# A change to a kernel

A Trainium2 kernel in raw Bass. Each change is traced through the code before it is run; then its result is given, and at the end why.

## The inputs

From the reference program:

~~~python
D_MODEL = 1024
BATCH = 1
SEQ = 512
DEPTH = 1
HEAD_DIM = 64
D_MIX = D_MODEL
N_HEADS_A = (D_MIX // 2) // HEAD_DIM
N_KV_A = 2
N_HEADS_B = (D_MIX // 2) // HEAD_DIM
DILATED_CONFIGS = ((128, 1), (512, 4), (2048, 16))
Q_BLOCK = 128
GRID_W = 64
ROPE_THETA = 10000.0
D_FF = 2816
EPS = 1e-6
NEG_INF = -1e30
A_Q = N_HEADS_A * HEAD_DIM
A_KV = N_KV_A * HEAD_DIM
B_QKV = N_HEADS_B * HEAD_DIM
QKV_COLS = A_Q + 2 * A_KV + 3 * B_QKV
QKV_SPLITS = (A_Q, A_Q + A_KV, A_Q + 2 * A_KV, A_Q + 2 * A_KV + B_QKV, A_Q + 2 * A_KV + 2 * B_QKV)
DEPTH_2 = 2
A_HEADS = 4
A_QK_DIM = 64
A_V_DIM = 2 * A_QK_DIM
A_QK_COLS = A_HEADS * 2 * A_QK_DIM
A_WIDTH = A_HEADS * A_V_DIM
ROPE_THETA_2 = 500000.0
ROPE_DIM = A_QK_DIM // 4
NEG_INF_2 = -1e30
C_WIDTH = 512
CONV_WIDTH = 3
R_HEADS = 4
R_QK_DIM = 64
R_V_DIM = 2 * R_QK_DIM
R_QK_COLS = R_HEADS * R_QK_DIM
R_WIDTH = R_HEADS * R_V_DIM
R_CHUNK = 128
RET_THETA = 10000.0
N_BRANCH = 3
BRANCH_WIDTH = 512
IN_COLS = sum(SPLIT_SIZES)
def setup_inputs(seed=0):
    out = dict(first_inputs(seed))
    for name, value in second_inputs(seed + 1).items():
        if name != "x":
            out[name + "_2"] = value
    return out
def setup_inputs(seed=0):
    import zlib
    import numpy as np
    out = dict(_drawn_inputs(seed))
    spreads = {}
    factors = {'ffn1_post_g': 3.504,
     'mix_post_g': 3.168,
     'q_norm_g': 6.005,
     'k_norm_g': 5.891,
     'ffn2_pre_g': 5.113,
     'ffn2_post_g': 6.965,
     'norm_g_2': 6.168,
     'attn_lambda_2': 2.84,
     'attn_subln_g_2': 200.0,
     'final_norm_g_2': 158.902}
    for name, (base, spread) in spreads.items():
        noise = np.random.default_rng([zlib.crc32(name.encode()), seed]).standard_normal(out[name].shape)
        drawn = base * np.exp(spread * noise) if base else spread * noise
        out[name] = __import__('jax').numpy.asarray(drawn.astype(out[name].dtype))
    for name, factor in factors.items():
        out[name] = (out[name] * factor).astype(out[name].dtype)
    return out
~~~

## The kernel

This version passes the check below. Parts that the changes do not touch are left out, as marked.

~~~python
import math
from contextlib import ExitStack
import numpy as np
import concourse.bass as bass
from concourse import mybir
ALU = mybir.AluOpType
ACT = mybir.ActivationFunctionType
AX = mybir.AxisListType
F32 = mybir.dt.float32
F32R = mybir.dt.float32r
BF16 = mybir.dt.bfloat16
P = 128
SEQ = 512
NC = SEQ // P
D = 1024
KD = D // P
FF = 2816
KF = FF // P
HD = 64
EPS = 1e-6
RING = 6
LEAD = 4
TAIL = 4
SLAB = 1024
# ... lines 25 to 34 left out
S_FFN = [0, N_IN + N_DOWN + N_QKV + N_OUT]
# ... lines 36 to 85 left out
def slab_slots():
    beside = {S_QKV: RING + 2, S_FFN[1]: RING, S_LAYER0: RING + 2, S_LAYER0 + N_LAYER: RING + 2}
    slot_of, turn_of, freed_by, users = [], [], [], [[] for _ in range(RING + 4)]
    for s in range(N_SLABS):
        first = next((b for b in beside if s in (b + 2, b + 3)), None)
# ... lines 91 to 101 left out
def build(nc, x, ffn1_pre_g, ffn1_post_g, ffn1_w_gate, ffn1_w_up, ffn1_w_down, mix_pre_g, mix_post_g,
# ... lines 103 to 105 left out
    with ExitStack() as ctx:
# ... lines 107 to 119 left out
        x_tok = put("x_tok", [NC, D])
# ... lines 121 to 126 left out
        raw_slots = [w_raw[:, i, :] for i in range(RING)]
        lo_slots = [w_lo[:, i, :] for i in range(RING)]
        hi_slots = [w_hi[:, i, :] for i in range(RING)]
        gains_at = place[0]
        g_pre = put("g_pre", [D])
# ... lines 132 to 139 left out
        xn = put("xn", [2, D])
# ... lines 141 to 145 left out
        def on(name, shape, kb, dtype=F32):
# ... lines 147 to 227 left out
        for i, off in enumerate((48, 64, 0, 8)):
            spot = area + 1024 * off
            raw_slots.append(at(f"x_raw{i}", [SLAB], F32, spot)[:, :])
            lo_slots.append(at(f"x_lo{i}", [SLAB], F32R, spot)[:, :])
            hi_slots.append(at(f"x_hi{i}", [SLAB], F32R, spot + 4 * SLAB)[:, :])
        bank = [ctx.enter_context(nc.psum_tensor(f"bank{i}", [P, SEQ], F32)) for i in range(8)]
        def f32(t):
            return t.bitcast(F32)
# ... lines 236 to 239 left out
        ss_x, root_x, inv_x = (col(123), col(124)), (col(125), col(126)), (col(5), col(6))
# ... lines 241 to 255 left out
            return col(114 + 2 * par + comp, n)
        sub_a = stat[:, 8:56]
        def sem(name):
            return ctx.enter_context(nc.semaphore(name))
# ... lines 260 to 265 stand in the diff
        tabs1_in, tabs2_in = sem("tabs1_in"), sem("tabs2_in")
        swap_in, swap_ready, count_in = sem("swap_in"), sem("swap_ready"), sem("count_in")
        decay_in = sem("decay_in")
        ident_ready = sem("ident_ready")
# ... lines 270 to 275 left out
        x_half, inv_ready, xn_half = sem("x_half"), sem("inv_ready"), sem("xn_half")
        rtx_done = sem("rtx_done")
        xn_ready = sem("xn_ready")
        tr_done = sem("tr_done")
        xth_done, xtl_done = sem("xth_done"), sem("xtl_done")
        tg_done = sem("tg_done")
        act_step, dve_step, pool_step = sem("act_step"), sem("dve_step"), sem("pool_step")
        out_done = sem("out_done")
# ... lines 284 to 318 left out
        slot_of, turn_of, freed_by = slab_slots()
# ... lines 320 to 356 left out
        def _(sp):
            def load(s, shape, src):
                if freed_by[s] > 0:
                    sp.wait_ge(w_used, freed_by[s])
                if s in (S_OUT1 + 4, S_OUT1 + 5):
                    sp.wait_ge(pv_done, STEPS // 2)
                dst = raw_slots[slot_of[s]][:, 0:shape[0] * shape[1]].rearrange("p (k n) -> p k n", k=shape[0])
                sp.dma_start(dst, src).then_inc(raw_in[slot_of[s]], 16)
            def gain(dst, src, done):
                sp.dma_start(dst[:, :], src.broadcast_to([P, D])).then_inc(done, 16)
# ... lines 367 to 386 left out
            def load_x(c):
                sp.dma_start(x_tok[:, c, :], x_v[:, c, :]).then_inc(x_in[c], 16)
# ... lines 389 to 391 left out
            def first_between(i):
                if i in (1, 2):
                    load_x(1 + i)
                if i == 5:
                    gain(g_post, ffn1_post_g, post_in)
                    sp.wait_ge(xn_ready, 4)
# ... lines 398 to 401 left out
            for g, (c0, width) in enumerate(QKV_GROUPS):
# ... lines 403 to 406 left out
                if g == 1:
                    sp.wait_ge(w_used, S_QKV)
                    sp.dma_start(rope1_sb[:, :, :], rope1).then_inc(tabs1_in, 16)
                    sp.dma_start(qk_gain[:, 0, :], q_norm_g.broadcast_to([P, HD])).then_inc(tabs1_in, 16)
                    sp.dma_start(qk_gain[:, 1, :], k_norm_g.broadcast_to([P, HD])).then_inc(tabs1_in, 16)
            for j in range(UNITS):
# ... lines 413 to 415 left out
                if j == 1:
                    sp.dma_start(swap_sb[:, :], swap).then_inc(swap_in, 16)
                    sp.dma_start(cos_t[:, :], rope_t[:, 0, :]).then_inc(swap_in, 16)
                    sp.dma_start(sin_t[:, :], rope_t[:, 1, :]).then_inc(swap_in, 16)
                    sp.dma_start(log_cnt[:, :, :], log_count).then_inc(count_in, 16)
            s = S_OUT1
            for half in range(2):
                for kp in range(KD // 2):
                    if s == S_OUT1 + 6:
                        sp.wait_ge(mx_done, 2 * STEPS)
# ... lines 426 to 429 left out
            def second_between(i):
                if i == 5:
                    sp.wait_ge(xn_ready, 12)
# ... lines 433 to 435 left out
            for l in range(LAYERS):
                s = layer_start(l)
                wi, wb = tiles(w_in_2[l]), w_branch_2[l]
                for g, c0 in enumerate((AQ, AK, AV, AZ, RQK, RZ, RV)):
# ... lines 440 to 445 left out
                    if g == 1:
                        sp.wait_ge(w_used, layer_start(l))
                        sp.wait_ge(xtl_done, 8 * (4 + l))
                        sp.dma_start(rope2_sb[:, :, :], rope2).then_inc(tabs2_in, 16)
                        sp.dma_start(tri_sb[:, :], tri).then_inc(tabs2_in, 16)
                        sp.dma_start(sub_g[:, :], attn_subln_g_2[l:l + 1, :].broadcast_to([P, P]))\
                            .then_inc(tabs2_in, 16)
                        sp.dma_start(lam_in[:, :], attn_lambda_2[l:l + 1].rearrange("o a b -> o (a b)")
                                     .broadcast_to([P, 4 * HD])).then_inc(tabs2_in, 16)
                        sp.dma_start(conv_w[:, :, :], conv_w_2[l]).then_inc(tabs2_in, 16)
                        sp.dma_start(decay_sb[:, :, :], decay).then_inc(decay_in, 16)
# ... lines 457 to 460 left out
                for jj in range(4):
                    for b in range(3):
                        for jh in range(2):
                            c0 = GATE + b * D + (2 * jj + jh) * P
# ... lines 465 to 468 left out
                    if jj == 0:
                        sp.wait_ge(r_a_done, 16 * (l + 1))
                        gain(g_pre, norm_g_2[1:2, :] if l == 0 else final_norm_g_2.rearrange("(o d) -> o d", o=1),
                             pre_in)
                out_loads(s, w_out_2[l])
            out_v = out.rearrange("o (c p) d -> p (o c) d", p=P)
            for c in range(NC):
                sp.wait_ge(xn_ready, 20 + c + 1)
                sl = slice(0, D) if c < NC - 1 else slice(512, D)
# ... lines 478 to 484 stand in the diff
        def _(pool):
            pool.memset(ident[:, :], 0.0).then_inc(pool_step, 1)
            pool.wait_ge(pool_step, 1)
            pool.affine_select(out=ident[:, :], in_=ident[:, :], compare_op=ALU.not_equal, fill=1.0, base=0,
                               pattern=[[-1, P]], channel_multiplier=1).then_inc(ident_ready, 1)
            def lows(a, b):
                for s in range(a, b):
                    pool.wait_ge(hi_ready, s + 1)
                    i = slot_of[s]
                    pool.tensor_tensor(lo_slots[i], raw_slots[i], f32(hi_slots[i]), ALU.subtract).then_inc(lo_ready, 1)
# ... lines 495 to 500 left out
            def out_low(pair):
                hi, lo = head_out(pair)
                pool.wait_ge(ohi_done, pair + 1)
                pool.tensor_tensor(lo, o_sum[:, pair % 2, :], f32(hi), ALU.subtract).then_inc(olo_done, 1)
            def normalise(k):
                pool.wait_ge(rd_done, k + 1)
                for e in range(2):
                    p = probs_of(k)[:, e, :]
                    pool.tensor_scalar(p, p, inv_sum(k, e), 1.0, ALU.mult, ALU.mult).then_inc(pn_done, 1)
            def unit_sum(j):
                pool.wait_ge(us_done, j + 1)
                pool.tensor_tensor(u_sum[:, :], u_cos[j][:, :], u_sin[:, :], ALU.add)\
                    .then_inc(un_done, 1)
            def unit_low(j):
# ... lines 515 to 522 stand in the diff
                if k % 4 == 2 and k >= 6:
                    out_low((k - 6) // 4)
                if k % 3 == 2 and 0 <= k // 3 < UNITS:
                    unit_sum(k // 3)
                if k % 3 == 0 and 1 <= k // 3 <= UNITS:
                    unit_low(k // 3 - 1)
                if k % 3 == 1 and k > 0:
                    lows(done, slabs_cast(k))
                    done = slabs_cast(k)
            for l in range(LAYERS):
                upto = layer_start(l) + N_PROJ_A + LEAD
                lows(done, upto)
                for i in range(16):
# ... lines 536 to 539 left out
                    pool.tensor_scalar(p, p, factor2(n % 2), 1.0, ALU.mult, ALU.mult).then_inc(pw_done, 1)
                    lows(upto + i, upto + i + 1)
                done = upto + 16
                conv = layer_start(l) + N_PROJ_A + N_PROJ_B
                for h in range(4):
                    upto = conv + 16 + h + h // 2
                    lows(done, upto)
                    done = upto
                    pool.wait_ge(rqh_done, 4 * l + h + 1)
                    pool.tensor_tensor(sq_lo[:, :], r_sq[:, :], f32(sq_hi[:, :]), ALU.subtract).then_inc(rql_done, 1)
            lows(done, N_SLABS)
        @block.scalar
        def _(act):
# ... lines 553 to 557 left out
            cast = [0]
            def highs(upto):
                for s in range(cast[0], min(upto, N_SLABS)):
                    i = slot_of[s]
                    act.wait_ge(raw_in[i], 16 * (turn_of[s] + 1))
                    act.activation(hi_slots[i], raw_slots[i], ACT.Copy).then_inc(hi_ready, 1)
                    cast[0] = s + 1
            def norm_f(b, c):
# ... lines 566 to 570 left out
                link(act.activation(junk[:, 512:D], bank[c][:, :], ACT.Square, accum_out=ss_b))
                link(act.activation(ss_f, ss_b, ACT.Identity, bias=m * EPS, scale=m / D))
                act.activation(root_f[c % 2], ss_a, ACT.Sqrt, bias=ss_f, scale=m / D).then_inc(rtf_done, 1)
            def norm_x(b, c):
                if b == 0:
                    act.wait_ge(x_in[c], 16)
                else:
                    act.wait_ge(x_done, 4 * (b - 1) + c + 1)
                if c >= 2 or b >= 1:
# ... lines 580 to 587 stand in the diff
            def boundary(b):
                first = norm_f if b in (1, 2, 3) else (lambda b, c: None)
                s = stage_end(b)
                highs(s + 2)
                first(b, 0)
                if b == 2:
                    highs(s + 4)
# ... lines 595 to 597 left out
                    take_high(b, 0)
                    norm_f(b, 2)
                    take_high(b, 1)
# ... lines 601 to 603 left out
                    take_high(b, 2)
                    take_high(b, 3)
                    return
                norm_x(b, 0)
                highs(s + 4)
                if b == 5:
                    norm_x(b, 1)
                    act.wait_ge(x_half, 1)
                    link(act.activation(junk[:, 0:512], x_tok[:, 3, 0:512], ACT.Square, accum_out=ss_a))
                    act.activation(ss_f, ss_a, ACT.Identity, bias=EPS, scale=1.0 / D)
                    norm_x(b, 2)
                    act.wait_ge(x_done, 24 - 4)
                    act.wait_ge(xn_ready, 22)
# ... lines 617 to 623 stand in the diff
                        first(b, c + 1)
                    if b < 5:
                        take_high(b, c)
                    if c + 1 < NC:
                        norm_x(b, c + 1)
            def ffn(n):
                s0, f0 = S_FFN[n], KF * n
                def hidden_high(f):
                    act.wait_ge(h_done, f0 + 1 + f)
                    act.activation(h_hi[:, f, :], h_raw[:, f % 2, :], ACT.Copy).then_inc(hhi_done, 1)
                for f in range(KF):
                    act.wait_ge(w_used, s0 + 2 * f + 1)
# ... lines 636 to 639 left out
                    highs(s0 + 2 * f + LEAD + 1)
                    if f >= 1:
                        hidden_high(f - 1)
                    highs(s0 + 2 * f + LEAD + 2)
                hidden_high(KF - 1)
                highs(s0 + N_IN + N_DOWN)
            act.wait_ge(ident_ready, 1)
# ... lines 647 to 655 stand in the diff
            norm_x(0, 3)
            take_high(0, 2)
            take_high(0, 3)
            ffn(0)
            boundary(1)
            s = S_QKV
            highs(s + 6)
            for c in range(NC):
# ... lines 664 to 670 left out
                act.activation(qa_tok[:, c, :], bank[c][:, :], ACT.Copy).then_inc(qsq_done, 1)
                highs(s + 6 + min(c, 2))
                act.wait_ge(qss_done, c + 1)
                act.activation(q_root[:, 8 * c:8 * c + 8], q_ss[:, 8 * c:8 * c + 8], ACT.Sqrt, bias=EPS, scale=1.0 / HD)\
                    .then_inc(qrt_done, 1)
            def take_turned(u):
                src, (hi, _), is_q = unit(u)
                act.wait_ge(qt_done, u + 1)
                act.activation(hi, src[:, :], ACT.Copy, scale=0.125 if is_q else 1.0).then_inc(qkh_done, 1)
            for c in range(NC):
# ... lines 681 to 684 left out
                act.activation(kv_tok[:, c, :], bank[4 + c][:, 0:256], ACT.Copy).then_inc(kv_evac, 1)
            act.wait_ge(kv_evac, NC)
            act.activation(k_sq[:, :, :], kv_tok[:, :, 0:P], ACT.Square).then_inc(ksq_done, 1)
            highs(s + 9)
            act.activation(va_hilo[:, :, :, 0:HD], kv_tok[:, :, P:2 * P].rearrange("p c (h d) -> p c h d", h=2),
                           ACT.Copy).then_inc(vhi_done, 1)
            act.wait_ge(kss_done, 1)
            act.activation(k_root, k_ss, ACT.Sqrt, bias=EPS, scale=1.0 / HD).then_inc(krt_done, 1)
            act.wait_ge(swap_in, 48)
            act.activation(swap_r[:, :], swap_sb[:, :], ACT.Copy).then_inc(swap_ready, 1)
# ... lines 695 to 700 left out
            for c in range(NC):
# ... lines 702 to 705 left out
                act.activation(vb_hilo[c // 2][:, c % 2, :, 0:HD], bank[c][:, :].rearrange("p (h d) -> p h d", h=8),
                               ACT.Copy).then_inc(vhi_done, 1)
# ... lines 708 to 723 left out
            def unit_raw(j):
# ... lines 725 to 727 left out
                act.activation(u_hi[:, :], bank[0][:, :], ACT.Copy).then_inc(uh_done, 1)
            def unit_high(j):
                act.wait_ge(un_done, j + 1)
                act.activation(unit_home(j)[:, 0, :], u_sum[:, :], ACT.Copy).then_inc(unh_done, 1)
            def low_rows(v):
# ... lines 733 to 735 left out
                act.activation(o_low[0:HD, :], bank[7][HD:P, :], ACT.Copy).then_inc(olow_done, 1)
            def out_high(pair):
                act.wait_ge(osum_done, 2 * pair + 2)
                act.activation(head_out(pair)[0], o_sum[:, pair % 2, :], ACT.Copy).then_inc(ohi_done, 1)
# ... lines 740 to 760 left out
            for l in range(LAYERS):
# ... lines 762 to 765 left out
                def evacuate(g, dst):
                    for c in range(NC):
                        wait_group_chunk(act, l, g, c)
                        act.activation(dst(c), bank[4 * (g == 1) + c][:, :], ACT.Copy).then_inc(pj_evac, 1)
                def pair_high(t):
# ... lines 771 to 774 left out
                    act.activation(k_hi, kb, ACT.Copy).then_inc(t2h_done, 1)
                highs(s + 6)
                for c in range(NC):
# ... lines 778 to 781 left out
                    act.activation(qk2[:, c, 0:512], bank[c][:, :], ACT.Copy).then_inc(pj_evac, 1)
# ... lines 783 to 805 left out
                for i in range(18):
# ... lines 807 to 820 left out
                    if i == 16:
                        act.wait_ge(w_used, conv + 1)
                        act.activation(cc_sb[:, :], bank[4][:, :], ACT.Copy).then_inc(cc_done, 1)
                    if 1 <= i <= 16:
# ... lines 825 to 827 left out
                        act.activation(pt2_hi[:, m % 2, 0:w], bank[6][:, 0:w], ACT.Copy).then_inc(p2h_done, 1)
# ... lines 829 to 838 left out
                def root(sub):
                    act.activation(sub[:, 16:32], sub[:, 0:16], ACT.Sqrt, bias=EPS, scale=1.0 / P).then_inc(sub_rt, 1)
                def branch_high(c):
                    act.wait_ge(bt_done, 4 * l + c + 1)
                    act.activation(ba_hi[:, :, cols(c)], bank[4][:, :].rearrange("p (k n) -> p k n", k=4),
                                   ACT.Copy).then_inc(bth_done, 1)
                def retained_high(h):
                    act.wait_ge(br_ready, 8 * l + 4 + h + 1)
                    act.activation(br_hi[:, h, :], r_out[:, h, :], ACT.Copy).then_inc(bth_done, 1)
                def out_squares(h):
# ... lines 849 to 853 left out
                    act.activation(sq_hi[:, :], r_sq[:, :], ACT.Copy).then_inc(rqh_done, 1)
# ... lines 855 to 864 left out
                for i in range(16):
# ... lines 866 to 873 left out
                    act.activation(pt2_hi[:, n % 2, 0:w], ret_a[:, n % 2, 0:w], ACT.Copy).then_inc(r_h_done, 1)
# ... lines 875 to 878 left out
                    if i < 15 and kind == 0:
                        act.wait_ge(w_used, conv + i + 2)
                        act.wait_ge(u_done, 4 * l + t)
                        act.activation(cc_sb[:, :], bank[4][:, :], ACT.Copy).then_inc(cc_done, 1)
                    if kind == 0:
                        act.wait_ge(y_done, 4 * l + t)
                        act.activation(c_hi[:, t - 1, :], y_sb[:, :], ACT.Copy).then_inc(ch_done, 1)
# ... lines 886 to 904 left out
                for nn in range(12):
# ... lines 906 to 913 left out
                    if nn % 3 == 2:
                        for jh in range(2):
                            k = 2 * (nn // 3) + jh
                            act.wait_ge(ms_done, 8 * l + k + 1)
                            act.activation(m_hi(k), m_sum[:, jh, :], ACT.Copy).then_inc(mh_done, 1)
# ... lines 919 to 921 left out
        def _(dve):
# ... lines 923 to 927 left out
            def scaled(b, c):
# ... lines 929 to 933 left out
                for half, bk in enumerate((bank[4 + c], bank[c])):
                    sl = cols(half, 512)
                    ins = dve.scalar_tensor_tensor(out=xn[:, c % 2, sl], in0=bk[:, :], scalar=inv_f[c % 2],
                                                   in1=g_post[:, sl], op0=ALU.mult, op1=ALU.mult)
                link(ins)
            def added(c):
                dve.tensor_tensor(x_tok[:, c, :], x_tok[:, c, :], xn[:, c % 2, :], ALU.add).then_inc(x_done, 1)
            def new_x(b, c):
# ... lines 942 to 944 left out
                elif b >= 4:
                    wait_chunk_sums(dve, b, c)
                    for half, bk in enumerate((bank[4 + c], bank[c])):
                        sl = cols(half, 512)
                        ins = dve.tensor_tensor(x_tok[:, c, sl], bk[:, :], x_tok[:, c, sl], ALU.add)
                    ins.then_inc(x_done, 1)
            def normed(b, c):
                dve.wait_ge(rtx_done, 4 * b + c + 1)
                link(dve.reciprocal(inv_x[c % 2], root_x[c % 2]))
                if c == 0:
                    dve.wait_ge(pre_in, 16 * (b + 1))
                if b in (0, 4) and c >= 2:
# ... lines 957 to 966 stand in the diff
                                            f32(xt_hi[:, ks, cols(c)]), ALU.subtract).then_inc(xtl_done, 1)
            def boundary(b):
                if b == 2:
                    new_x(b, 0)
# ... lines 971 to 973 left out
                    take_low(b, 0)
                    scaled(b, 2)
                    take_low(b, 1)
# ... lines 977 to 980 left out
                    take_low(b, 2)
                    take_low(b, 3)
# ... lines 983 to 985 left out
                if b == 5:
# ... lines 987 to 989 left out
                    dve.tensor_tensor(x_tok[:, 3, 0:512], bank[7][:, :], x_tok[:, 3, 0:512], ALU.add).then_inc(x_half, 1)
# ... lines 991 to 993 left out
                    dve.tensor_tensor(xn[:, 1, 0:512], x_tok[:, 3, 0:512], g_pre[:, 0:512], ALU.mult)
                    wait_chunk_sums(dve, b, 3)
                    dve.tensor_tensor(x_tok[:, 3, 512:D], bank[3][:, :], x_tok[:, 3, 512:D], ALU.add).then_inc(x_done, 1)
                    dve.wait_ge(rtx_done, 24)
                    dve.reciprocal(inv_x[1], root_x[1]).then_inc(inv_ready, 1)
                    dve.wait_ge(inv_ready, 1)
                    dve.scalar_tensor_tensor(out=xn[:, 1, 512:D], in0=x_tok[:, 3, 512:D], scalar=inv_x[1],
                                             in1=g_pre[:, 512:D], op0=ALU.mult, op1=ALU.mult).then_inc(xn_ready, 1)
                    return
                for c in range(NC):
                    if c + 1 < NC:
                        new_x(b, c + 1)
                    if b < 5:
                        take_low(b, c)
                    if c + 1 < NC:
                        normed(b, c + 1)
            def ffn(n):
                s0, f0 = S_FFN[n], KF * n
                def hidden_low(f):
                    dve.wait_ge(hhi_done, f0 + 1 + f)
                    dve.tensor_tensor(h_lo[:, f, :], h_raw[:, f % 2, :], f32(h_hi[:, f, :]), ALU.subtract)\
                        .then_inc(hlo_done, 1)
                for f in range(KF):
                    dve.wait_ge(w_used, s0 + 2 * f + 2)
# ... lines 1018 to 1021 left out
                    dve.tensor_tensor(h_raw[:, f % 2, :], bank[gate_up_banks(f)[1]][:, :], act_gate[:, f % 2, :],
                                      ALU.mult).then_inc(h_done, 1)
                    if f >= 1:
                        hidden_low(f - 1)
                hidden_low(KF - 1)
# ... lines 1027 to 1032 stand in the diff
            boundary(1)
            def rotate(src, dst, blocks, half, cos, sin, heads, tmp_cos=t_cos, tmp_sin=t_sin):
                n = heads * blocks * 2 * half
                tc = tmp_cos[:, 0:n].rearrange("p (h d) -> p h d", h=heads)
                dve.tensor_tensor(tc, src, cos.unsqueeze(1).to_broadcast([P, heads, blocks * 2 * half]), ALU.mult)
# ... lines 1038 to 1040 left out
                for t in range(2):
                    ins = dve.tensor_tensor(ts[:, :, :, t, :], xs[:, :, :, 1 - t, :],
                                            sn[:, :, t, :].unsqueeze(1).to_broadcast([P, heads, blocks, half]),
                                            ALU.mult)
# ... lines 1045 to 1053 left out
            def normal_rope(c, src, n, inv, tab, tok, dsts):
                link(dve.tensor_tensor(tok, src, inv.unsqueeze(2).to_broadcast([P, n, HD]), ALU.mult))
                return rotate(tok, dsts, 2, 16, axial[:, tab, 0, c, :], axial[:, tab, 1, c, :], n)
            for c in range(NC):
                dve.wait_ge(qsq_done, c + 1)
                square_sums(q_sq[:, c % 2, :], 8, q_ss[:, 8 * c:8 * c + 8]).then_inc(qss_done, 1)
                if c == 0:
                    dve.wait_ge(tabs1_in, 48)
                    for i in range(2):
                        cos, sin = rope1_sb[:, :, 0:HD], rope1_sb[:, :, HD:2 * HD]
                        dve.tensor_tensor(axial[:, i, 0, :, :], cos,
                                          qk_gain[:, i, :].unsqueeze(1).to_broadcast([P, NC, HD]), ALU.mult)
# ... lines 1066 to 1089 left out
            dve.tensor_tensor(va_hilo[:, :, :, HD:P], kv_tok[:, :, P:2 * P].rearrange("p c (h d) -> p c h d", h=2),
                              f32(va_hilo[:, :, :, 0:HD]), ALU.subtract).then_inc(vlo_done, 1)
# ... lines 1092 to 1101 left out
            for c in range(NC):
                dve.wait_ge(vhi_done, c + 2)
                v = vb_hilo[c // 2][:, c % 2, :, :]
                dve.tensor_tensor(v[:, :, HD:P], bank[c][:, :].rearrange("p (h d) -> p h d", h=8),
                                  f32(v[:, :, 0:HD]), ALU.subtract).then_inc(vlo_done, 1)
            def row_maximum(k, e):
# ... lines 1108 to 1119 left out
                if e == 1:
                    link(ins)
                    dve.tensor_scalar(neg_max(k, 0, 2), row_max(k, 0, 2), -1.0, None, ALU.mult).then_inc(mx_done, 2)
# ... lines 1123 to 1125 left out
            def probs_low(k, e):
                v, j = divmod(k, 2)
                dve.wait_ge(pth_done, 2 * k + e + 1)
                dve.tensor_tensor(pt_lo[:, v % 2, e, :, cols(j)],
                                  turned_t_bank(e)[:, :].rearrange("p (j q) -> p j q", j=NC),
                                  f32(pt_hi[:, v % 2, e, :, cols(j)]), ALU.subtract).then_inc(ptl_done, 1)
            def unit_cos(j):
# ... lines 1133 to 1136 left out
                dve.tensor_tensor(u_cos[j][:, :], bank[0][:, :], cos_t[:, :], ALU.mult).then_inc(uc_done, 1)
            def unit_sin(j):
                dve.wait_ge(ur_done, j + 1)
                dve.tensor_tensor(u_sin[:, :], bank[0][:, :], sin_t[:, :], ALU.mult).then_inc(us_done, 1)
# ... lines 1141 to 1169 left out
            for l in range(LAYERS):
# ... lines 1171 to 1197 left out
                def pair_low2(t):
# ... lines 1199 to 1202 left out
                    dve.tensor_tensor(k_lo, kb, f32(k_hi), ALU.subtract).then_inc(t2l_done, 1)
                def value_low(hi, lo, first):
                    for c in range(NC):
                        dve.wait_ge(pj_evac, first + c + 1)
                        dve.tensor_tensor(lo[:, c, :], bank[c][:, :], f32(hi[:, c, :]), ALU.subtract)\
                            .then_inc(v2lo_done, 1)
                def map_maxima(i):
# ... lines 1210 to 1221 left out
                    dve.tensor_scalar(neg_max2(par, 0, 2), max2, -1.0, None, ALU.mult).then_inc(nm2_done, 1)
# ... lines 1223 to 1225 left out
                for c in range(NC):
                    dve.wait_ge(pj_evac, pj + 8 + c + 1)
                    dve.tensor_tensor(va_pair[:, c, :, P:2 * P], bank[c][:, :].rearrange("p (h d) -> p h d", h=4),
                                      f32(va_pair[:, c, :, 0:P]), ALU.subtract).then_inc(v2lo_done, 1)
# ... lines 1230 to 1236 left out
                for i in range(17):
# ... lines 1238 to 1240 left out
                    if i < 16:
# ... lines 1242 to 1247 left out
                        dve.tensor_tensor(factor2(par, 1), factor2(par, 1), neg_lam, ALU.mult).then_inc(c2_done, 1)
# ... lines 1249 to 1256 left out
                        dve.scalar_tensor_tensor(out=p2[:, 2 * par, 0:w], in0=p2[:, 2 * par + 1, 0:w],
                                                 scalar=factor2(par, 1), in1=p2[:, 2 * par, 0:w],
                                                 op0=ALU.mult, op1=ALU.add).then_inc(w2_done, 1)
                        if i == 15:
                            value_low(vr_hi, vr_lo, pj + 24)
                    if i >= 1:
# ... lines 1263 to 1265 left out
                        dve.tensor_tensor(pt2_lo[:, m % 2, 0:w], bank[6][:, 0:w], f32(pt2_hi[:, m % 2, 0:w]),
                                          ALU.subtract).then_inc(p2l_done, 1)
# ... lines 1268 to 1272 left out
                def branch_low(c):
                    dve.wait_ge(bth_done, 8 * l + c + 1)
                    dve.tensor_tensor(ba_lo[:, :, cols(c)], bank[4][:, :].rearrange("p (k n) -> p k n", k=4),
                                      f32(ba_hi[:, :, cols(c)]), ALU.subtract).then_inc(btl_done, 1)
# ... lines 1277 to 1280 left out
                def normed_out(h):
# ... lines 1282 to 1284 left out
                    dve.tensor_tensor(r_out[:, h, :], r_out[:, h, :], rz[:, h, :], ALU.mult).then_inc(br_ready, 1)
# ... lines 1286 to 1294 left out
                for i in range(16):
# ... lines 1296 to 1307 left out
                    if kind == 1:
                        dve.wait_ge(cc_done, 4 * l + t + 1)
                        dve.wait_ge(w_used, layer_start(l) + N_PROJ_A + N_PROJ_B + i + 2)
                        dve.tensor_tensor(u_sb[:, 2:SEQ + 2], bank[5][:, :], cc_sb[:, :], ALU.mult).then_inc(u_done, 1)
# ... lines 1312 to 1320 left out
                    if kind == 3:
                        dve.wait_ge(w_used, layer_start(l) + N_PROJ_A + N_PROJ_B + i + 2)
                        dve.tensor_tensor(y_sb[:, :], bank[5][:, :], y_sb[:, :], ALU.mult).then_inc(yb_done, 1)
                        dve.wait_ge(yb_done, 4 * l + t + 1)
                        dve.wait_ge(cz_done, 4 * l + t + 1)
                        dve.tensor_tensor(y_sb[:, :], y_sb[:, :], cz_sb[:, :], ALU.mult).then_inc(y_done, 1)
# ... lines 1327 to 1331 left out
                    dve.tensor_tensor(pt2_lo[:, n % 2, 0:w], ret_a[:, n % 2, 0:w], f32(pt2_hi[:, n % 2, 0:w]),
                                      ALU.subtract).then_inc(r_l_done, 1)
# ... lines 1334 to 1340 left out
                    if 4 <= i < 8:
                        c = i - 4
                        dve.wait_ge(z_done, 8 * l + c + 1)
                        dve.tensor_tensor(o2[:, c, :], o2[:, c, :], az[:, c, :], ALU.mult).then_inc(br_ready, 1)
# ... lines 1345 to 1348 left out
                for nn in range(12):
# ... lines 1350 to 1359 left out
                    for jh in range(2):
                        dve.wait_ge(gs_done, 2 * n + jh + 1)
                        src, g = bank[b4 + 2 + jh][:, :], gate_sb[:, jh, :]
                        if b == 0:
# ... lines 1364 to 1366 left out
                            dve.tensor_tensor(m_sum[:, jh, :], src, g, ALU.mult).then_inc(gm_done, 1)
                        else:
                            dve.tensor_tensor(m_tmp[:, :], src, g, ALU.mult).then_inc(gm_done, 1)
# ... lines 1370 to 1376 left out
                    if b == 2:
                        for jh in range(2):
                            k = 2 * jj + jh
                            dve.wait_ge(mh_done, 8 * l + k + 1)
                            dve.tensor_tensor(m_lo(k), m_sum[:, jh, :], f32(m_hi(k)), ALU.subtract)\
# ... lines 1382 to 1384 left out
        def _(pe):
            def transposes(dst, src):
                for k, blk in enumerate(src):
                    ins = pe.matmul(dst[:, cols(k)], blk, ident[:, :], is_transpose=True)
                return ins
            def three(out_ap, a, b, first, last):
                (ah, al), (bh, bl) = a, b
                pe.matmul(out_ap, ah, bh, start=first, stop=False)
# ... lines 1393 to 1399 stand in the diff
                             for w in (hi_slots[i], lo_slots[i]))
            def x_part(k, c=None):
                sl = slice(0, SEQ) if c is None else cols(c)
                return xt_hi[:, k, sl], xt_lo[:, k, sl]
            def feature_tile(s, dst):
                ready(s)
# ... lines 1406 to 1408 left out
            def half_tile(s, dst, half):
                if half == 0:
                    ready(s)
# ... lines 1412 to 1415 left out
            def token_group(s, banks, width=512):
                nk = 2 * 512 // width
                for k0 in range(0, KD, nk):
                    ready(s)
# ... lines 1420 to 1426 left out
            def chunk_group(s, b):
                for c in range(NC):
                    for q in range(4):
                        if q in (0, 2):
                            pe.wait_ge(xtl_done, 2 * (4 * b + c) + q // 2 + 1)
                        if c == 0:
                            ready(s + q)
# ... lines 1434 to 1437 left out
                            ins.then_inc(w_used, 1)
                    if c < NC - 1:
                        ins.then_inc(tg_done, 1)
                    if c < 2:
# ... lines 1442 to 1449 stand in the diff
                    banks = bank[4:8] if half == 0 else bank[0:4]
                    for kp in range(n_k // 2):
                        if half == 1 and kp == n_k // 2 - TAIL:
                            break
                        if half == 0:
                            part_ready(2 * kp + 2)
                        ready(s)
                        for k in range(2):
                            for c in range(NC):
                                if half == 0 and made(kp, c):
                                    continue
# ... lines 1461 to 1466 left out
                for c in range(NC):
                    for q in range(TAIL):
                        kp = n_k // 2 - TAIL + q
                        if c == 0:
                            ready(s + q)
# ... lines 1472 to 1478 left out
                    if c < NC - 1:
                        ins.then_inc(acc_done, 1)
                    if b < 5 and c >= 2 and b != 2:
                        turn_chunk(b, c - 2)
# ... lines 1483 to 1495 stand in the diff
                        if half == 1:
                            ins.then_inc(w_used, 1)
                        elif q in (1, 2):
                            turn_chunk(b, 1 + q)
                for f in range(2, KF):
# ... lines 1501 to 1503 left out
                    elif f > 3:
                        pe.wait_ge(silu_done, f0 + f - 1)
                    feature_tile(s0 + 2 * f, bank[gate][:, :])
                    if f > 3:
                        pe.wait_ge(h_done, f0 + f - 1)
                    feature_tile(s0 + 2 * f + 1, bank[up][:, :])
# ... lines 1510 to 1514 left out
                out_product(s0 + N_IN, 1 + 2 * n, KF, lambda k, c: (h_hi[:, k, cols(c)], h_lo[:, k, cols(c)]),
                            hidden_ready)
            def keep_busy(n):
                for _ in range(n):
                    pe.matmul(bank[7][:, 0:P], ident[:, :], ident[:, :], is_transpose=True)
            pe.wait_ge(ident_ready, 1)
            keep_busy(36)
# ... lines 1522 to 1528 stand in the diff
            for q in range(2):
                ready(s + 4 + q)
                for c in range(NC):
                    for k in range(4):
# ... lines 1533 to 1536 left out
                    elif q == 1:
# ... lines 1538 to 1540 left out
            def value_slab(q):
                ready(s + 6 + q)
                for c in range(NC):
# ... lines 1544 to 1550 left out
                    elif q == 3:
# ... lines 1552 to 1875 left out
~~~

## The check

Each version is built for the chip and then run in the instruction-level simulator with its race detector on. The run must end, and the outputs must be finite and agree with the reference within bounds. A version can fail by a data race, a semaphore race, a deadlock, NaN or inf, wrong values, a read of memory that it has not written, or a refusal by the build. The simulator fills memory that was never written with NaN and refuses most reads of bytes that still belong to an earlier tile.

## Change 1, to the kernel above

~~~diff
--- before.py
+++ after.py
@@ -260,6 +260,7 @@
         raw_in = [sem(f"raw_in{i}") for i in range(RING + 4)]
         hi_ready = sem("hi_ready")
         lo_ready = sem("lo_ready")
+        first_hi, first_lo, second_lo, xn_first = sem("first_hi"), sem("first_lo"), sem("second_lo"), sem("xn_first")
         w_used = sem("w_used")
         x_in = [sem(f"x_in{c}") for c in range(NC)]
         pre_in, post_in = sem("pre_in"), sem("post_in")
@@ -478,7 +479,7 @@
                 sp.dma_start(out_v[:, c, sl], xn[:, c % 2, sl]).then_inc(out_done, 16)
                 if c == 1:
                     sp.wait_ge(out_done, 32)
-            sp.wait_ge(xn_half, 1)
+            sp.wait_ge(xn_first, 1)
             sp.dma_start(out_v[:, NC - 1, 0:512], xn[:, 1, 0:512]).then_inc(out_done, 16)
             sp.wait_ge(out_done, 16 * (NC + 1))
         @block.gpsimd
@@ -515,8 +516,14 @@
                 pool.wait_ge(unh_done, j + 1)
                 hi, lo = unit_home(j)[:, 0, :], unit_home(j)[:, 1, :]
                 pool.tensor_tensor(lo, u_sum[:, :], f32(hi), ALU.subtract).then_inc(unl_done, 1)
+            pool.wait_ge(first_hi, 1)
+            pool.tensor_tensor(lo_slots[0][:, 0:512], raw_slots[0][:, 0:512], f32(hi_slots[0][:, 0:512]),
+                               ALU.subtract).then_inc(first_lo, 1)
+            pool.wait_ge(hi_ready, 1)
+            pool.tensor_tensor(lo_slots[0][:, 512:SLAB], raw_slots[0][:, 512:SLAB], f32(hi_slots[0][:, 512:SLAB]),
+                               ALU.subtract).then_inc(lo_ready, 1)
             done = slabs_cast(-2)
-            lows(0, done)
+            lows(2, done)
             for k in range(-1, STEPS + 3):
                 if k + 1 < STEPS:
                     normalise(k + 1)
@@ -580,8 +587,9 @@
                     act.wait_ge(xn_ready, 4 * b + c - 1)
                 link(act.activation(junk[:, :], x_tok[:, c, :], ACT.Square, accum_out=ss_x[c % 2]))
                 act.activation(root_x[c % 2], ss_x[c % 2], ACT.Sqrt, bias=EPS, scale=1.0 / D).then_inc(rtx_done, 1)
-            def take_high(b, c):
-                for half, bk in enumerate((bank[c], bank[4 + c])):
+            def take_high(b, c, halves=(0, 1)):
+                for half in halves:
+                    bk = bank[4 * half + c]
                     act.wait_ge(tr_done, 2 * (4 * b + c) + half + 1)
                     act.activation(xt_hi[:, 4 * half:4 * half + 4, cols(c)],
                                          bk[:, :].rearrange("p (k n) -> p k n", k=4), ACT.Copy).then_inc(xth_done, 1)
@@ -617,7 +625,7 @@
                     link(act.activation(junk[:, 512:D], x_tok[:, 3, 512:D], ACT.Square, accum_out=ss_b))
                     act.activation(root_x[1], ss_b, ACT.Sqrt, bias=ss_f, scale=1.0 / D).then_inc(rtx_done, 1)
                     act.wait_ge(inv_ready, 1)
-                    act.activation(xn[:, 1, 0:512], xn[:, 1, 0:512], ACT.Copy, scale=inv_x[1]).then_inc(xn_half, 1)
+                    act.activation(xn[:, 1, 0:512], xn[:, 1, 0:512], ACT.Copy, scale=inv_x[1]).then_inc(xn_first, 1)
                     return
                 for c in range(NC):
                     if c + 1 < NC:
@@ -647,9 +655,13 @@
             act.activation(root_x[0], ident[:, 0:1], ACT.Sqrt)
             norm_x(0, 0)
             norm_x(0, 1)
-            highs(1)
             take_high(0, 0)
-            take_high(0, 1)
+            act.wait_ge(raw_in[slot_of[0]], 16)
+            act.activation(hi_slots[0][:, 0:512], raw_slots[0][:, 0:512], ACT.Copy).then_inc(first_hi, 1)
+            take_high(0, 1, (0,))
+            act.activation(hi_slots[0][:, 512:SLAB], raw_slots[0][:, 512:SLAB], ACT.Copy).then_inc(hi_ready, 1)
+            cast[0] = 1
+            take_high(0, 1, (1,))
             highs(3)
             norm_x(0, 2)
             highs(4)
@@ -957,10 +969,17 @@
                     dve.wait_ge(tr_done, 2 * (4 * b + c - 1))
                 if b == 5 and c >= 2:
                     dve.wait_ge(out_done, 32)
+                if b == 0 and c == 1:
+                    dve.scalar_tensor_tensor(out=xn[:, 1, 0:512], in0=x_tok[:, 1, 0:512], scalar=inv_x[1],
+                                             in1=g_pre[:, 0:512], op0=ALU.mult, op1=ALU.mult).then_inc(xn_first, 1)
+                    dve.scalar_tensor_tensor(out=xn[:, 1, 512:D], in0=x_tok[:, 1, 512:D], scalar=inv_x[1],
+                                             in1=g_pre[:, 512:D], op0=ALU.mult, op1=ALU.mult).then_inc(xn_ready, 1)
+                    return
                 dve.scalar_tensor_tensor(out=xn[:, c % 2, :], in0=x_tok[:, c, :], scalar=inv_x[c % 2], in1=g_pre[:, :],
                                          op0=ALU.mult, op1=ALU.mult).then_inc(xn_ready, 1)
-            def take_low(b, c):
-                for half, bk in enumerate((bank[c], bank[4 + c])):
+            def take_low(b, c, halves=(0, 1)):
+                for half in halves:
+                    bk = bank[4 * half + c]
                     dve.wait_ge(xth_done, 2 * (4 * b + c) + half + 1)
                     ks = slice(4 * half, 4 * half + 4)
                     dve.tensor_tensor(xt_lo[:, ks, cols(c)], bk[:, :].rearrange("p (k n) -> p k n", k=4),
@@ -1027,6 +1046,15 @@
             for h in (0, 2):
                 normed(0, h)
                 normed(0, h + 1)
+                if h == 0:
+                    take_low(0, 0, (0,))
+                    take_low(0, 1, (0,))
+                    take_low(0, 0, (1,))
+                    take_low(0, 1, (1,))
+                    dve.wait_ge(hi_ready, 2)
+                    i = slot_of[1]
+                    dve.tensor_tensor(lo_slots[i], raw_slots[i], f32(hi_slots[i]), ALU.subtract).then_inc(second_lo, 1)
+                    continue
                 take_low(0, h)
                 take_low(0, h + 1)
             ffn(0)
@@ -1393,7 +1421,10 @@
                 pe.matmul(out_ap, ah, bl, start=False, stop=False)
                 return pe.matmul(out_ap, al, bh, start=False, stop=last)
             def ready(s):
-                pe.wait_ge(lo_ready, s + 1)
+                if s == 1:
+                    pe.wait_ge(second_lo, 1)
+                else:
+                    pe.wait_ge(lo_ready, max(s, 1))
             def slab(s, k, n, width):
                 i = slot_of[s]
                 return tuple(w[:, 0:n * width].rearrange("p (k n) -> p k n", k=n)[:, k, :]
@@ -1442,8 +1473,11 @@
                         turn_chunk(b, c + 2)
                 return s + 4
             def turn_chunk(b, c):
-                pe.wait_ge(xn_ready, 4 * b + c + 1)
                 for half, bk in enumerate((bank[c], bank[4 + c])):
+                    if half == 0 and (b, c) == (0, 1):
+                        pe.wait_ge(xn_first, 1)
+                    else:
+                        pe.wait_ge(xn_ready, 4 * b + c + 1)
                     transposes(bk, [xn[:, c % 2, cols(4 * half + k)] for k in range(4)]).then_inc(tr_done, 1)
             def out_product(s, b, n_k, part, part_ready, made=lambda kp, c: False):
                 for half in range(2):
@@ -1483,13 +1517,18 @@
             def ffn(n):
                 s0, f0, b = S_FFN[n], KF * n, 2 * n
                 for half in range(2):
-                    pe.wait_ge(xtl_done, 2 * (4 * b + 2 * half + 2) - 1)
+                    first = (b, half) == (0, 0)
+                    pe.wait_ge(xtl_done, 2 if first else 2 * (4 * b + 2 * half + 2) - 1)
                     for q in range(4):
                         dst = bank[gate_up_banks(q // 2)[q % 2]]
-                        if half == 0:
+                        if first and q == 0:
+                            pe.wait_ge(first_lo, 1)
+                        elif half == 0:
                             ready(s0 + q)
                         for k in range(KD):
                             if q == 0 and k == KD // 2:
+                                if first:
+                                    ready(s0)
                                 pe.wait_ge(xtl_done, 2 * (4 * b + 2 * half + 2))
                             xh, xl = (v[:, cols(half, 256)] for v in x_part(k))
                             ins = three(dst[:, cols(half, 256)], slab(s0 + q, k, KD, P), (xh, xl), k == 0, k == KD - 1)
@@ -1522,7 +1561,7 @@
             turn_chunk(0, 0)
             keep_busy(6)
             turn_chunk(0, 1)
-            keep_busy(8)
+            keep_busy(6)
             ffn(0)
             s = S_QKV
             chunk_group(s, 1)
~~~

### Trace

1. Hunks in order.
 - Semaphores `first_hi`, `first_lo`, `second_lo`, `xn_first` are added; the printed hunks leave the `xn_half` declaration standing.
 - SP's last wait moves from `xn_half` to `xn_first`, threshold still 1.
 - Pool forms slab 0's low in two halves (`first_lo`, then `lo_ready`), and `lows` starts at 2.
 - `take_high` gets `halves`.
 - ACT's last scaling of `xn[:, 1, 0:512]` increments `xn_first`.
 - ACT casts slab 0 in two halves, interleaved with `take_high(0, 1)`.
 - DVE `normed(0, 1)` is split: `xn_first`, then `xn_ready`. `take_low` gets `halves`.
 - DVE reorders the lows of chunks 0 and 1 and forms slab 1's low (`second_lo`).
 - PE `ready` is renumbered, `turn_chunk` waits per half, `ffn` splits its first waits, and `keep_busy(8)` becomes 6.

2. Slab counts. Are `hi_ready` and `lo_ready` still numbered correctly? ACT casts `hi_slots[0][:, 0:512]` (`first_hi` 1), then 512:1024 (`hi_ready` 1), and sets `cast[0] = 1`. `highs(3)` casts slabs 1 and 2, giving `hi_ready` 2 and 3. Pool waits `first_hi` 1 and `hi_ready` 1, leaving `lo_ready` at 1. `lows(2, done)` waits `hi_ready` 3 for slab 2 and leaves `lo_ready` at 2. So slab s >= 2 corresponds to `lo_ready` = s. PE: s=0 waits 1, s=1 waits `second_lo`, s=2 waits 2, and a middle slab s=40 waits 40. This agrees with `max(s, 1)`.

3. Can slab 1's buffers be overwritten under DVE? DVE waits `hi_ready` 2, reads raw and high, writes low, and increments `second_lo`. PE's use of slab 1 waits on that, and its `w_used` comes later. SP reloads a slot behind `w_used`, and the next cast waits for `raw_in`. The chain therefore covers DVE as well as Pool. Whether some unprinted line also waits on `lo_ready` by the old number cannot be seen.

4. PE's first product, q=0, half=0. `first_lo` 1 covers columns 0:512, which are k=0..3 at width 128. Its high half is ordered through Pool's `first_hi` wait. At k=4, `if first: ready(s0)` waits `lo_ready` 1, covering 512:1024. For q=1, `ready(1)` waits `second_lo`; for q=2, `lo_ready` 2. At half=1 the slabs are already established on PE.

5. Activation halves. ACT gives `xth_done` 1, 2 for chunk 0, then 3 and 4 for chunk 1's halves. DVE takes (0,h0) at 1, (1,h0) at 3, (0,h1) at 2 and (1,h1) at 4. The increment `xtl_done` 2 thus means half 0 of both chunks, exactly what k=0..3 read for `cols(0, 256)`. At k=4 PE waits for 4. For half=1 the waits are 7 and 8, and chunks 2 and 3 come in the old order (5, 6, 7, 8), so those hold.

6. PSUM. `bank[4 * half + c]` yields the same banks: chunk 1 uses 1 and 5. The earlier start at `xtl_done` 2 guarantees banks 0 and 1 evacuated, but no longer bank 4. Does q=0 write bank 4? That depends on `gate_up_banks`, which is left out. `turn_chunk(b, 1 + q)` fills banks 2, 6, 3 and 7 during half 0, so the first gate/up banks should lie among 0, 1, 4 and 5. No finding can rest on that.

7. `xn` in the opening. DVE writes `xn[:, 1, 0:512]` and signals `xn_first` 1. PE's `turn_chunk(0, 1)` half 0 reads those columns after it; half 1 waits `xn_ready` 2. The tuple test admits only (0, 1). `inv_x[1]` is linked before and `pre_in` was waited at c=0. The early `return` skips only the general write. `normed(0, 3)` waits `tr_done` 4, after both halves. ACT's `norm_x(0, 3)` waits `xn_ready` 2, behind both DVE reads of `inv_x[1]` in DVE's in-order stream.

8. Does the new DVE wait close a cycle? `hi_ready` 2 comes from `highs(3)`, before ACT's `norm_x(0, 2)`, and needs only the slab DMA. DVE's `take_low(0, 1, (1,))` needs ACT's last `take_high(0, 1, (1,))`, which needs `tr_done` 4, reached by PE from `xn_ready` 2. All of these are upstream; no cycle. Operands are SBUF slices of matching 512 columns, legal on ACT, Pool and DVE; Pool touches no PSUM.

9. The other user of `xn_first`. It now has two producers: DVE in `normed(0, 1)` and ACT at the end, `act.activation(xn[:, 1, 0:512], xn[:, 1, 0:512], ACT.Copy, scale=inv_x[1]).then_inc(xn_first, 1)`. No clear appears in the printed code. Value after chunk 1 of boundary 0: 1. Value after ACT's last scaling: 2. SP waits `sp.wait_ge(xn_first, 1)`. That threshold was met near the beginning, so at the end SP does not stop there.

10. Does another wait order the last DMA after ACT's scaling? Before it, SP's c=3 trip waits `xn_ready` 24. That increment is on DVE's `xn[:, 1, 512:D]` write, which follows `inv_ready`. ACT's scaling also follows `inv_ready`; the two are siblings. DVE never waits on ACT's scaling, so `xn_ready` 24 says nothing about it. `out_done` 32 concerns chunks 0 and 1. SP thus issues the read of `xn[:, 1, 0:512]` while ACT's in-place write of the same bytes is unordered with it. The DMA may send unscaled or partly scaled values; the final `out_done` wait does not help.

11. Is it instead a semaphore race? ACT's increment follows `inv_ready`, which follows the whole DVE program including the first increment. The increments are ordered 1 then 2, and the first always meets both waits at 1. The semaphore is deterministic but signals the wrong event; the memory access is what lacks order.

12. Weighing. The slab renumbering, half splits and waits close on printed lines; the bank for q=0 remains unseen. The reused `xn_first` with its threshold left at 1 removes the only edge from ACT's last scaling to the output DMA, on every schedule. Even if timing gives good values, a detector that follows ordering should report it. The forecast is a data race on `xn[:, 1, 0:512]` at the tail.

Verdict before the run: it fails with a data race (chance of passing: 4 in 100).

### Result

The version failed with a data race.

~~~text
RaceCondition: Single-core race (core 0)
READ(xn_61) without proper synchronization with prior op WRITE(xn_61) which is Activation instruction #1189, but this READ is only synchronized with Activation instructions through #1188. The current op is SDMA packets on HWDGE queue of SP (qSPDynamicHW) engines 0,1,2,3,4,5,6,7,8,9,10,11,12,13,14,15 (#370 on engine 0).
Prior Instruction I-4399 : ACT Activation wait:S[inv_ready]>=1 out=[dt.float32@xn_61_set+1024:[[2048, 128], [1, 512]]] in=[dt.float32@xn_61_set+1024:[[2048, 128], [1, 512]], 0, dt.float32@stat_64_set+6:[[176, 128], [1, 1]], 0] func=ActivationFunctionType.Copy  update:S[xn_first]++1
Current Instruction I-890 :  SP DMACopy wait:S[xn_first]>=1 out=[dt.float32@out_set+393216:[[1024, 128], [1, 512]]] in=[dt.float32@xn_61_set+1024:[[2048, 128], [1, 512]]] queue=qSPDynamicHW mode=Copy oob_is_err=True cce_op=AluOpType.bypass single_packet=False ant_dge_precooked=True  update:S[out_done]+=16
~~~

## Trying a fix

Steps 9 and 10 found this. I-4399 is ACT's last scaling, whose `S[xn_first]++1` is the second increment; I-890 is SP's final load of `xn[:, 1, 0:512]` for `out`, whose `S[xn_first]>=1` the first one met. A repair must wait on ACT's own event; `xn_half` is still declared.

~~~diff
--- before.py
+++ after.py
@@ -480,5 +480,5 @@
                 if c == 1:
                     sp.wait_ge(out_done, 32)
-            sp.wait_ge(xn_first, 1)
+            sp.wait_ge(xn_half, 1)
             sp.dma_start(out_v[:, NC - 1, 0:512], xn[:, 1, 0:512]).then_inc(out_done, 16)
             sp.wait_ge(out_done, 16 * (NC + 1))
@@ -626,5 +626,5 @@
                     act.activation(root_x[1], ss_b, ACT.Sqrt, bias=ss_f, scale=1.0 / D).then_inc(rtx_done, 1)
                     act.wait_ge(inv_ready, 1)
-                    act.activation(xn[:, 1, 0:512], xn[:, 1, 0:512], ACT.Copy, scale=inv_x[1]).then_inc(xn_first, 1)
+                    act.activation(xn[:, 1, 0:512], xn[:, 1, 0:512], ACT.Copy, scale=inv_x[1]).then_inc(xn_half, 1)
                     return
                 for c in range(NC):
~~~

`xn_half` now has one increment, from ACT's last scaling, and SP waits for it at 1, so the DMA follows the write. `xn_first` keeps only the DVE increment that PE waits for. No semaphore is added and no count moves. The remaining risk lies in the opening, likely in the bank that q = 0 writes or in an unprinted wait on `lo_ready`; the run got as far as the tail without reporting either. Chance of passing: 91 in 100.

The patched version passed the check.

The run confirms that the tail race is gone; it was in the simulator, the patched version not being run on a chip. The patch cures the fault and gives up no part of the change but the two moves from `xn_half` to `xn_first`. "SP's final load" is wrong: that DMA stores to `out`. "no count moves" is wrong too: `xn_first` now ends at 1 instead of 2, `xn_half` at 1. The forecast's risk about the bank of q = 0 was a guess at left-out lines.

## Why change 1 failed

The deciding rule comes from the code and the message: a wait orders only the increments needed to reach its threshold. Before the change, `xn_half` protected these lines, because its only printed increment was ACT's scaling.

A chip can be harmed: the Trainium skill's big-picture page says that engines run in parallel, synchronise only through semaphores, and that unsynced access to the same memory is a real hazard.

The trace in hindsight. The forecast before the failing run was right. Steps 9 and 10 decided it: the counter's two values, 1 then 2, against a wait of 1, and the proof that `xn_ready` 24 gives no edge from ACT's scaling.

Step 11 is false in "follows the whole DVE program": DVE's final write of `xn[:, 1, 512:D]` comes after its own `inv_ready` wait, as step 10 says. ACT's increment follows DVE up to the `inv_ready` increment, which is enough for the order 1 then 2.

Three smaller slips do not touch the verdict. In step 1, the wait that moves is not SP's last: `sp.wait_ge(out_done, 16 * (NC + 1))` comes after it. In step 8, `hi_ready` 2 does not need only the slab DMA: `highs(3)` stands behind `take_high(0, 1, (1,))` in ACT's stream, so it also needs `tr_done` 4, which still closes no cycle. Nor are all the operands there 512 columns of SBUF: DVE's subtraction for slab 1 covers all 1024 columns, and the `take_high` and `take_low` calls read PSUM banks.

Step 6 rested on the left-out `gate_up_banks`, and step 3 on unprinted users of `lo_ready`. The patched version keeps both parts of the change and passes, which settles those doubts for the simulator's check.

To carry over. When a wait uses a semaphore that has other increments too, and nothing clears it, recount which increments can meet the threshold. If the threshold can be met without the increment that the wait stands for, check whether another wait supplies the lost edge. If none does, raise the threshold so that it needs that increment, or keep a separate semaphore.
